# A change to a kernel

A Trainium2 kernel in raw Bass. Each change is traced through the code before it is run; then its result is given, and at the end why.

## The inputs

From the reference program:

~~~python
D_MODEL = 2048
BATCH = 1
SEQ = 256
DEPTH = 2
HEAD_DIM = 128
ATTN_WIDTH = D_MODEL // 2
N_Q_HEADS = ATTN_WIDTH // HEAD_DIM
N_KV_HEADS = max(1, N_Q_HEADS // 4)
GQA_GROUP = N_Q_HEADS // N_KV_HEADS
KV_WIDTH = N_KV_HEADS * HEAD_DIM
WINDOW = 128
BLOCK = 128
GMLP_WIDTH = D_MODEL - ATTN_WIDTH
GMLP_HEAD_DIM = 128
N_GMLP_HEADS = GMLP_WIDTH // GMLP_HEAD_DIM
CHUNK = 128
IN_WIDTH = ATTN_WIDTH + 2 * KV_WIDTH + 2 * GMLP_WIDTH
D_FF = 5632
CONV_WIDTH = 3
ROPE_THETA = 10000.0
EPS = 1e-6
MASK_VALUE = -1e30
DEPTH_2 = 1
CTX_LEN = 256
GRID_W = 64
N_MOD = 6
D_MIX = D_MODEL
HY_W = D_MIX // 2
HY_GROUPS = 8
HY_ORDER = 2
HY_PROJ = (HY_ORDER + 1) * HY_W
HY_CONV = 3
HY_POS_EMB = 33
HY_FILT_H = 64
HY_TARGET = 1e-2
HY_FAST = 0.3
HY_SLOW = 1.5
SSD_W = D_MIX - HY_W
SSD_HEADDIM = 64
SSD_HEADS = SSD_W // SSD_HEADDIM
SSD_GROUPS = 2
SSD_HPG = SSD_HEADS // SSD_GROUPS
SSD_STATE = 128
SSD_CONV = 3
SSD_CHUNK = 128
SSD_XBC = SSD_W + 2 * SSD_GROUPS * SSD_STATE
def setup_inputs(seed=0):
    out = dict(first_inputs(seed))
    for name, value in second_inputs(seed + 1).items():
        if name != "x":
            out[name + "_2"] = value
    return out
def setup_inputs(seed=0):
    import zlib
    import numpy as np
    out = dict(_drawn_inputs(seed))
    spreads = {}
    factors = {'norm1_g': 3.058,
     'q_norm_g': 8.0,
     'k_norm_g': 8.0,
     'sink': 8.0,
     'sgu_ln_g': 8.0,
     'sgu_ln_b': 8.0,
     'b_s': 7.067,
     'attn_out_g': 5.664,
     'sgu_out_g': 5.943,
     'norm2_g': 5.311,
     'conv_b': 8.0,
     'ctx_2': 6.403,
     'c_ctx_2': 8.0,
     'norm1_w_2': 11.172,
     'hy_conv_b_2': 37.171,
     'filt_freq_2': 2.672,
     'hy_norm_w_2': 56.856,
     'ssd_conv_b_2': 64.0,
     'ssd_d_2': 64.0,
     'ssd_norm_w_2': 56.0,
     'norm2_w_2': 11.215}
    for name, (base, spread) in spreads.items():
        noise = np.random.default_rng([zlib.crc32(name.encode()), seed]).standard_normal(out[name].shape)
        drawn = base * np.exp(spread * noise) if base else spread * noise
        out[name] = jnp.asarray(drawn.astype(out[name].dtype))
    for name, factor in factors.items():
        out[name] = (out[name] * factor).astype(out[name].dtype)
    return out
~~~

## The kernel

This version passes the check below. Parts that the changes do not touch are left out, as marked.

~~~python
import math
import numpy as np
D, TOK, TT, P = 2048, 256, 2, 128
KT = D // P
CH = 512
NS = 4
HD, NQ, NKV = 128, 8, 2
DFF = 5632
FT = DFF // P
NPAIR = DFF // CH
EPS = 1e-6
HYW = SSW = 1024
HY_EMB, HY_HID = 33, 64
NH, PH = 16, 64
# ... lines 15 to 43 left out
def program(nc, t, out):
# ... lines 45 to 49 left out
    ds = bass.ds
    base = [(nc.sbuf_base + 31) // 32 * 32]
    def sb(name, shape, dtype=F32, at=None):
        size = 4 * int(np.prod(shape[1:]))
        if at is None:
            at = base[0]
            base[0] = at + (size + 31) // 32 * 32
        return nc.alloc_sbuf_tensor_at(name, shape, dtype, offset=at), at
# ... lines 58 to 69 stand in the diff
    band, at_band = sb("band_sb", [P, TT, TOK])
    one, zero = sbt("one", [P, 1]), sbt("zero", [P, 1])
    table, at_table = sb("table", [P, 408])
    staged = sbt("staged", [P, 5, P])
    mod = sbt("mod", [P, 96, 2])
    b_ada = sbt("b_ada_sb", [P, 96])
    silu_c = sbt("silu_c", [P, 2, KT])
# ... lines 77 to 97 left out
    ss2, rstd2 = sbt("ss2", [P, 2, 16]), sbt("rstd2", [P, 2, 16])
    in_h, U = sb("in_h", [P, KT, TOK], F32R)
    in_l = sbt("in_l", [P, KT, TOK], F32R)
# ... lines 101 to 148 left out
    at = lambda kb: U + int(kb * 1024)
# ... lines 150 to 164 left out
    hy = [sbt(f"hy{i}", [P, TT, HYW], at=at(64 + 8 * i)) for i in range(3)]
    xs = [sbt(f"xs_{n}", [P, TT, SSW], at=at(88 + 8 * i)) for i, n in enumerate(("x", "ctx"))]
# ... lines 167 to 172 left out
    dt_raw, dt_abs, dt_exp, dt_w, dt_w2, dt_q, dt_relu, dt_v, dt_da, dt_cum, dt_wc = dtn
    xw = [sbt(f"xw{i}", [P, TT, SSW], at=at(72 + 8 * i)) for i in range(2)]
    xdt = [sbt(f"xdt{i}", [P, TT, SSW], at=at(32 + 8 * i)) for i in range(2)]
    off_t = [sbt(f"off_t{i}", [P, CH], at=at(60 + 2 * i)) for i in range(2)]
    dlh = [sbt(f"dlh{i}", [P, 2, 3 * P], at=at(3 * i)) for i in range(2)]
    decays = [sbt(f"decays{i}", [P, 2, 3 * P], at=at(6 + 3 * i)) for i in range(2)]
    cbm = sbt("cbm", [P, 2, 2, 3 * P], at=at(12))
    h_sum = sbt("h_sum", [P, TT, HYW], at=at(0))
    h_0 = sbt("h_0", [P, TT, HYW], at=at(8))
# ... lines 182 to 193 stand in the diff
    hdn = [sbt("hdn0", [HY_HID, TOK], at=at(86)), sbt("hdn1", [HY_HID, TOK], at=at(112))]
    feats = sbt("feats_sb", [HY_EMB, TOK], at=at(112))
    g_rows = [sbt(f"g_rows{i}", [P, D], at=at(96 + 8 * i)) for i in range(2)]
    g_diag = sbt("g_diag", [P, 4, P], at=at_junk2)
    hid_h = sbt("hid_h", [P, KT, TOK], F32R, at(32))
    hid_l = sbt("hid_l", [P, KT, TOK], F32R, at(48))
# ... lines 200 to 203 left out
    masks = sbt("masks_sb", [P, 5, P], at=at_cos)
# ... lines 205 to 207 left out
    ps = lambda n: nc.alloc_psum_tensor(n, [P, CH], F32)
    acc = [[ps(f"acc{p}{i}") for i in range(TT)] for p in range(2)]
    tb = [ps(f"turn{i}") for i in range(2)]
# ... lines 211 to 213 left out
    w_hi = [sem(f"w_hi{s}") for s in range(NS)]
    w_lo = [sem(f"w_lo{s}") for s in range(NS)]
    w_free = [sem(f"w_free{s}") for s in range(NS)]
    acc_free = [sem(f"acc_free{p}") for p in range(2)]
    t_full = [sem(f"t_full{b}") for b in range(2)]
    t_free = [sem(f"t_free{b}") for b in range(2)]
# ... lines 220 to 222 left out
    stat, rstd = sem("stat"), sem("rstd")
# ... lines 224 to 235 left out
    idft_in, fnorm_in, x_up = sem("idft_in"), sem("fnorm_in"), sem("x_up")
    decay_in, fw3_in = sem("decay_in"), sem("fw3_in")
    mt_used, y_done = sem("mt_used"), sem("y_done")
# ... lines 239 to 241 left out
    xw_s, dlh_s, mt_s = sem("xw_s"), sem("dlh_s"), sem("mt_s")
    side_full = [sem(f"side_full{b}") for b in range(2)]
    side_free = [sem(f"side_free{b}") for b in range(2)]
    gate2_s, ssd_sq, mix_s = sem("gate2_s"), sem("ssd_sq"), sem("mix_s")
    sin_arg, sin_s, filt_s, filtered = sem("sin_arg"), sem("sin_s"), sem("filt_s"), sem("filtered")
    yf_s, conv_s, gdiag_s = sem("yf_s"), sem("conv_s"), sem("gdiag_s")
# ... lines 248 to 255 left out
    UL = U_UP + 4 * NPAIR
# ... lines 257 to 267 left out
    def rows(w, r0, n, c0, width=CH):
        return w[ds(r0, n * P), ds(c0, width)].rearrange("(k p) n -> p k n", p=P)
# ... lines 270 to 274 left out
    def layer_rows(name, l, n):
        return t[name][ds(l, 1)].rearrange("o (r p) -> (o r) p", p=P)
    W_X, W_H, W_Z = 3 * HYW, 0, 3 * HYW + SSW + 512 + 32
    CHUNKS = [(W_X, 24, CH), (W_X + CH, 28, CH), (W_X + 2 * CH, 32, 256), (W_X + 3 * CH, None, 32)]
    CHUNKS += [(W_H + c * CH, 4 * c, 0) for c in range(6)] + [(W_Z + c * CH, None, 0) for c in range(2)]
    DT = 3
# ... lines 281 to 287 stand in the diff
        return [(FIRST[j] + i, q) for i, q in enumerate([0] if j == DT else range(4) if j < SHARED else (0, 1, None, 2, 3))]
    def ring(n, q=0):
        return n % NS, q * 8 + (R2 + n // NS)
    def numbered(names, first):
        return {n: (i % 2, first + i // 2) for i, n in enumerate(names)}
# ... lines 293 to 298 left out
    for n in list(range(3)) + list(HY_CH):
        streams = "xc" if n < 3 else "x"
# ... lines 301 to 307 left out
    UNITS = numbered(order, UL + 2)
# ... lines 309 to 337 left out
    w_in_b, w_out_b = t["w_in_2"][0], t["w_out_2"][0]
    w1_b, w2_b = t["w_mlp1_2"][0], t["w_mlp2_2"][0]
    V_N1, V_N2, V_HY, V_SSD, V_CB, V_CW = 0, 16, 32, 40, 48, 84
# ... lines 341 to 351 left out
    def _(sp):
        def piece(src, s, r, n=4):
# ... lines 354 to 359 left out
        for r0, n, src in ((0, 16, t["c_2"][0]), (16, 16, t["c_ctx_2"])):
# ... lines 361 to 363 left out
        with sp.Fori(0, 2) as l:
# ... lines 365 to 375 left out
            for c, col in enumerate(IN_COLS):
                for s in range(NS):
                    piece(rows(w_in2, l * D + s * CH, 4, col), s, rnd(l, R_IN + c))
                if c == 0:
                    for dst, src in (
                        (gqk[:, 0], t["q_norm_g"][ds(l, 1)]), (gqk[:, 1], t["k_norm_g"][ds(l, 1)]),
                    ):
                        sp.dma_start(dst, src.rearrange("o (h d) -> o h d", h=2).to_broadcast([P, 2, 64])).then_inc(params, 16)
                    for dst, name, n in ((sink, "sink", NQ), (ln_g, "sgu_ln_g", 1024), (ln_b, "sgu_ln_b", 1024)):
                        sp.dma_start(dst[:], t[name][ds(l, 1)].to_broadcast([P, n])).then_inc(params, 16)
                    sp.wait_ge(x_sq, 16)
                    sp.dma_start(ws_raw[:], t["w_s"][ds(l, 1)].rearrange("o h p q -> p (o h) q")).then_inc(params, 16)
# ... lines 388 to 398 left out
        sp.wait_ge(t_full[0], unit(1, U_TAB)[1])
        sp.wait_ge(t_full[1], unit(1, U_TAB + 1)[1])
# ... lines 401 to 407 left out
        sp.dma_start(dt_b[:], t["dt_bias_2"].rearrange("o d h -> o (d h)").to_broadcast([P, 32])).then_inc(params2, 16)
        sp.dma_start(a_log[:], t["a_log_2"].rearrange("o d h -> o (d h)").to_broadcast([P, 32])).then_inc(params2, 16)
        sp.dma_start(d_res[:], t["ssd_d_2"].to_broadcast([P, NH])).then_inc(params2, 16)
# ... lines 411 to 415 left out
        sp.dma_start(masks[:], t["masks"]).then_inc(params2, 16)
        sp.dma_start(fw1[:], t["filt_w1_2"][0]).then_inc(filt_in, 16)
        sp.dma_start(fw2[:], t["filt_w2_2"][0]).then_inc(filt_in, 16)
        def piece2(n, src):
            s, r = ring(n)
            piece(src, s, r)
        for j, (col, _, _) in enumerate(CHUNKS):
            if j == DT:
                s, r = ring(FIRST[j])
                sp.wait_ge(w_free[s], r)
                sp.dma_start(dt_view(raw[s]), w_in_b[:, col:col + 32].rearrange("(k p) n -> p k n", p=P)).then_inc(w_loaded[s], 16)
                for u in ("tab", "tab2"):
                    sp.wait_ge(t_free[UNITS[u][0]], UNITS[u][1] + 1)
                sp.dma_start(dft[:], t["dft"]).then_inc(filt_in, 16)
                sp.dma_start(feats[:], t["feats"]).then_inc(filt_in, 16)
                continue
            for n, s in pieces_of(j):
                if s is None:
                    i, k = ADA2[n]
# ... lines 435 to 452 stand in the diff
            for n in range(32):
                c, k = n // NS % 4, n % NS
                if n < 16:
                    src = rows(w1_b, k * CH, 4, q * D + c * CH)
                else:
                    src = rows(w2_b, q * D + k * CH, 4, c * CH)
# ... lines 459 to 465 left out
    def _(pool):
        def root(k, dst, src, width):
            pool.wait_ge(stat, k)
            nc.gpsimd.tensor_tensor(dst, src, nhalf[:, 0:width], ALU.pow).then_inc(rstd, 1)
        def ctx_sums(i):
            m = pool.snap(i * KT)
            for k in range(KT):
# ... lines 473 to 476 left out
                if k == 0:
                    nc.gpsimd.tensor_tensor(ada_sum[1][:], ada_term[0][:], zero[:].to_broadcast([P, CH]), ALU.add).then_inc(term_used, 1)
# ... lines 479 to 505 left out
    def _(act_):
# ... lines 507 to 509 left out
        def gained_hi(l, u0, kt0, n, col):
            for i in range(n // 2):
                b, k = unit(l, u0 + i)
                act_.wait_ge(t_full[b], k)
                for j in range(2):
                    kt = 2 * i + j
# ... lines 516 to 721 left out
        def split_hi2(n, q=0):
            s, r = ring(n, q)
            act_.wait_ge(w_loaded[s], r * 16)
            if n == FIRST[DT]:
                nc.scalar.activation(dt_view(hi[s]), dt_view(raw[s]), ACT.Copy).then_inc(w_hi[s], 1)
            else:
                nc.scalar.activation(hi[s][:], raw[s][:], ACT.Copy).then_inc(w_hi[s], 1)
# ... lines 729 to 755 left out
        for u, at_, n in (("tab", V_N1, V_CW), ("tab2", V_CW, 108)):
# ... lines 757 to 761 left out
        for j in range(12):
            for n, s in pieces_of(j):
# ... lines 764 to 792 left out
                if (j, s) in ((SHARED + 3, 2), (SHARED + 4, 0)):
                    i = j - SHARED - 3
                    act_.wait_ge(sin_arg, i + 1)
                    nc.scalar.activation(hdn[i][:], hdn_a[:], ACT.Sin).then_inc(sin_s, 1)
            if j == DT:
                continue
            sl, r = ring(pieces_of(j)[-1][0])
            act_.wait_ge(w_free[sl], r + 1)
            for st_ in ("xc" if j < SHARED else "x"):
                p, k = USES["in", j, st_]
                for i in range(TT):
# ... lines 804 to 806 left out
                    else:
                        cols = 256 if (j, st_) == (2, "c") else CH
                        a = nc.scalar.activation(conv_buffers(j, st_)[0][:, i, 0:cols], acc[p][i][:, 0:cols], ACT.Copy)
                a.then_inc(acc_free[p], 1)
        for g in range(2):
            with act_.Fori(0, 4) as hp:
                for m in range(2):
                    h = act_.snap(hp * 2 + (8 * g + m))
                    for d in range(2):
                        b, k = UNITS["E", 0, d]
                        if d == 0:
                            act_.wait_ge(mt_used, h + 1)
                        act_.wait_ge(t_full[b], h + k)
                        nc.scalar.activation(decays[m][:, d], tb[b][:, 0:3 * P], ACT.Exp).then_inc(t_free[b], 1)
        act_.wait_ge(gate2_s, 1)
        for i in range(TT):
# ... lines 823 to 829 stand in the diff
                a = nc.scalar.activation(g_diag[:, f], ident[:], ACT.Copy, scale=mod[:, kt + f, 0:1])
            a.then_inc(gdiag_s, 1)
            b, k = UNITS["g", i]
# ... lines 833 to 838 stand in the diff
                for f in range(2):
                    kt = 2 * i + f
                    a = nc.scalar.activation(in_h[:, kt0 + kt], tb[b][:, f * TOK:(f + 1) * TOK], ACT.Copy, scale=table2[:, col + kt:col + kt + 1])
                a.then_inc(part2_hi, 1)
        def x_squares2(count, c):
# ... lines 844 to 853 stand in the diff
            xq = None if last else 0
            for n in range(32):
                if not (last and n >= 30):
                    s = (MLP0 + n + 2) % NS
                    r = ring(MLP0 + n + 2, q)[1]
                    act_.wait_ge(w_loaded[s], r * 16)
                    nc.scalar.activation(hi[s][:], raw[s][:], ACT.Copy).then_inc(w_hi[s], 1)
                if n % NS == 1 and 1 <= n // NS <= 4:
                    c = n // NS - 1
                    for u in range(2):
                        act_.wait_ge(t_full[u], kq + (MLP_U + c))
                        nc.scalar.activation(hid_h[:, 4 * c + 2 * u:4 * c + 2 * u + 2].rearrange("p k n -> p (k n)"), tb[u][:], ACT.Copy).then_inc(hid_hi, 1)
                if n < 16 and n % NS == 3:
                    p = n // NS % 2
                    act_.wait_ge(w_free[(MLP0 + n) % NS], ring(MLP0 + n, q)[1] + 1)
# ... lines 869 to 877 left out
    def _(dve):
        def split_lo(s, r, n=4):
            dve.wait_ge(w_hi[s], r)
            nc.vector.tensor_tensor(lo[s][:, 0:n], raw[s][:, 0:n], hi[s][:, 0:n].bitcast(F32), ALU.subtract).then_inc(w_lo[s], 1)
        def gained_lo(l, u0, kt0, n, col, h0):
            for i in range(n // 2):
                b, k = unit(l, u0 + i)
                dve.wait_ge(part_hi, l * 48 + (h0 + 2 * i + 2))
                for j in range(2):
                    kt = 2 * i + j
# ... lines 888 to 891 left out
        def normalise(l, k, sq):
# ... lines 893 to 896 left out
            dve.wait_ge(rstd, l * 7 + k)
            for i in range(TT):
                nc.vector.tensor_scalar(x_diag[:, i], ident[:], x_rstd[:, i:i + 1], None, ALU.mult).then_inc(xn_ready, 1)
        def modulate(i):
            dve.wait_ge(ada_post, i + 1)
            nc.vector.tensor_tensor(mod[:, ds(i * 4, 4)], side[0][:, 0:8].rearrange("p (f c) -> p f c", c=2),
                                    b_ada[:, ds(i * 4, 4)].unsqueeze(2).to_broadcast([P, 4, 2]), ALU.add).then_inc(ada_mod, 1)
# ... lines 904 to 931 left out
        with dve.Fori(0, 2) as l:
# ... lines 933 to 935 left out
            def head_sums(heads, n, at, scale, bias):
                ss = head_ss[:, at:at + TT * n]
                nc.vector.tensor_tensor(squares[:, :, 0:n], qk[:, :, heads:heads + n], qk[:, :, heads:heads + n], ALU.mult)
                dve.drain()
                nc.vector.tensor_reduce(ss.rearrange("p (t h) -> p t h", t=TT), squares[:, :, 0:n], X_AXIS, ALU.add)
                dve.drain()
                return nc.vector.tensor_scalar(ss, ss, scale, bias, ALU.mult, ALU.add)
# ... lines 943 to 1159 left out
        def split_lo2(n):
            s, r = ring(n)
            dve.wait_ge(w_hi[s], r)
            v = dt_view if n == FIRST[DT] else lambda w: w[:]
            nc.vector.tensor_tensor(v(lo[s]), v(raw[s]), v(hi[s]).bitcast(F32), ALU.subtract).then_inc(w_lo[s], 1)
# ... lines 1165 to 1175 left out
        def whole(names, full, low, high, which, shift, done):
# ... lines 1177 to 1180 left out
            for i, u in enumerate(names):
                b, k = UNITS[u]
                dve.wait_ge(t_full[b], k)
                for f in range(2):
                    kt = 2 * i + f
# ... lines 1186 to 1209 left out
        def step_widths():
            sl, r = ring(FIRST[DT])
# ... lines 1212 to 1253 left out
        for m, (kt, c, v) in enumerate(((16, 0, V_N1), (16, 1, V_N1), (64, 0, V_N2))):
# ... lines 1255 to 1283 left out
        for j in range(12):
            for n, s in pieces_of(j):
                if n + 2 in ADA2:
                    i, q = ADA2[n + 2]
                    sl, r = ring(n + 2)
                    dve.wait_ge(w_loaded[sl], r * 16)
                    c_sums(ada_last[i - 22], raw[sl], 4 * q, 4).then_inc(w_hi[sl], 1)
                    dve.drain().then_inc(w_lo[sl], 1)
                    dve.sem_inc(w_free[sl], 1)
# ... lines 1293 to 1308 left out
                if (j, s) == (SHARED + 1, 3):
# ... lines 1310 to 1312 left out
                    for d in range(2):
                        nc.vector.tensor_tensor(by_head(xw[d]), by_head(xs[1]), per_head(dt_wc[:, 0:2, d * NH:(d + 1) * NH]), ALU.mult).then_inc(xw_s, 1)
# ... lines 1315 to 1324 left out
        LE, GT, ONES, LT, GE = range(5)
        for g in range(2):
            dve.wait_ge(side_full[g], SIDE[g]["CB"] + 1)
            for d, blocks in enumerate((((0, 0, LE), (0, 1, None), (1, 1, LE)), ((1, 0, None), (1, 1, GE), (0, 0, GE)))):
                for n, (si, li, m) in enumerate(blocks):
                    o = cbm[:, g, d, n * P:(n + 1) * P]
                    src = side[g][:, si * TOK + li * P:si * TOK + (li + 1) * P]
                    if m is None:
                        a = nc.vector.tensor_copy(o, src)
# ... lines 1334 to 1355 stand in the diff
                for d in range(2):
                    dve.wait_ge(side_full[d], SIDE[d]["off", g, i] + 1)
                    nc.vector.tensor_tensor(off_t[d][:].rearrange("p (h w) -> p h w", w=PH), side[d][:].rearrange("p (h w) -> p h w", w=PH),
                                            dt_cum[:, i, d * NH + 8 * g:d * NH + 8 * g + 8].unsqueeze(2).to_broadcast([P, 8, PH]), ALU.mult).then_inc(side_free[d], 1)
                for d in range(2):
                    dve.drain()
                    nc.vector.tensor_tensor(xs[0][:, i, ch], xs[0][:, i, ch], off_t[d][:], ALU.add)
# ... lines 1363 to 1367 left out
        nc.vector.tensor_tensor(xs[0][:], xs[0][:], zg[:], ALU.mult).then_inc(gate2_s, 1)
        dve.wait_ge(ssd_sq, 1)
        nc.vector.tensor_scalar(ss2[:, 0, 0:4], ss2[:, 0, 0:4], 1.0 / 512, EPS, ALU.mult, ALU.add).then_inc(stat, 1)
        dve.wait_ge(rstd, 17)
        y_groups = xs[0][:].rearrange("p t (g w) -> p (t g) w", w=CH)
        nc.vector.tensor_tensor(y_groups, y_groups, rstd2[:, 0, 0:4].unsqueeze(2).to_broadcast([P, 4, CH]), ALU.mult).then_inc(mix_s, 1)
        dve.wait_ge(decay_in, 16)
        for o in range(2):
# ... lines 1376 to 1395 left out
            nc.vector.scalar_tensor_tensor(h_0[:], h_1[:], -1.0, h_0[:], ALU.mult, ALU.max).then_inc(filtered, 1)
# ... lines 1397 to 1403 left out
            for c in range(2):
                ch = slice(c * CH, (c + 1) * CH)
                dve.wait_ge(filt_s, 6 * o + 4 + c + 1)
                for m in range(2):
# ... lines 1408 to 1414 stand in the diff
                ch = slice(c * CH, (c + 1) * CH)
                dve.wait_ge(filt_s, 12 + 2 * o + c + 1)
                for m, (zi, zj) in enumerate(((0, 1), (1, 0))):
                    for ft in range(TT):
                        nc.vector.tensor_tensor(Yf[c][m][:, ft], acc[zi][ft][:], K[o][0][:, ft, ch], ALU.mult)
                        a = nc.vector.tensor_tensor(Yt[ft][:], acc[zj][ft][:], K[o][1][:, ft, ch], ALU.mult)
# ... lines 1421 to 1429 left out
            for c in range(2):
# ... lines 1431 to 1438 left out
                nc.vector.tensor_tensor(hy[0][:, :, ch], hy_t[:], hy[1 + o][:, :, ch], ALU.mult).then_inc(conv_s, 1)
                dve.drain()
        nc.vector.tensor_tensor(hy_sq[:], hy[0][:], hy[0][:], ALU.mult)
        dve.drain()
# ... lines 1443 to 1452 stand in the diff
                for f in range(2):
                    kt = 2 * i + f
# ... lines 1455 to 1460 stand in the diff
                a = nc.vector.tensor_tensor(res_t[p][:, i], acc[p][i][:], g_rows[g][:, ch], ALU.mult)
# ... lines 1462 to 1473 stand in the diff
        def hidden(q, last):
            hq = 8 * q if last else dve.snap(q * 8)
            aq = 4 * q if last else dve.snap(q * 4)
            for n in range(32):
                if not (last and n >= 30):
                    s = (MLP0 + n + 2) % NS
                    r = ring(MLP0 + n + 2, q)[1]
                    dve.wait_ge(w_hi[s], r)
                    nc.vector.tensor_tensor(lo[s][:], raw[s][:], hi[s][:].bitcast(F32), ALU.subtract).then_inc(w_lo[s], 1)
# ... lines 1483 to 1489 left out
                if n % NS == 3:
                    c, p = n // NS % 4, n // NS % 2
                    if n >= 16:
                        dve.wait_ge(w_free[(MLP0 + n) % NS], ring(MLP0 + n, q)[1] + 1)
# ... lines 1494 to 1507 left out
    def _(pe):
        def product(p, s, r, ah_, al_, k0, n, ktn):
            pe.wait_ge(w_lo[s], r)
            for k in range(n):
                kt = k0 + k
                for i in range(TT):
                    tok = slice(i * P, (i + 1) * P)
# ... lines 1515 to 1517 left out
            last.then_inc(w_free[s], 1)
        def ada_total(i):
            pe.wait_ge(ada_mod, i + 1)
            pe.wait_ge(a_used, i * ADA_PIECES + (ADA_PIECES + 2))
            pe.wait_ge(term_used, i * KT + (KT + 2))
# ... lines 1523 to 1535 left out
        def turn_normed1(l, u0):
            for u in range(KT // 2):
                b, k = unit(l, u0 + u)
                pe.wait_ge(t_free[b], k)
                for i in range(4):
                    kt, j = 2 * u + i // 2, i % 2
# ... lines 1542 to 1548 left out
        with pe.Fori(0, 2) as l:
# ... lines 1550 to 1655 left out
            def turn_chunk(j, c):
                pe.wait_ge(acc_free[c], l * AL[c] + j * 2 + (reads[c] + 2))
                for u in range(2):
# ... lines 1659 to 1663 left out
                    last.then_inc(t_full[u], 1)
# ... lines 1665 to 1687 left out
                    ada_total(l * NPAIR + (NPAIR - 1))
            reads[0] += 2 * NPAIR
            reads[1] += 2 * NPAIR
            with pe.Fori(1, 4) as c:
                r = pe.snap(rnd(l, R_DN) + c * 3)
# ... lines 1693 to 1699 stand in the diff
            wh, wl = (dt_view(hi[s]), dt_view(lo[s])) if dt else (hi[s], lo[s])
            for p, h_, l_, cols in streams:
                for k in range(KT if dt else 4):
                    kt = k0 + k
# ... lines 1704 to 1712 stand in the diff
            pe.wait_ge(acc_free[p], k)
            return p
        def read(use):
            p, k = USES[use]
            pe.wait_ge(acc_free[p], k + 1)
        def fill(u):
            b, k = UNITS[u]
            pe.wait_ge(t_free[b], k)
            return b
        def emptied(u):
            b, k = UNITS[u]
            pe.wait_ge(t_free[b], k + 1)
# ... lines 1725 to 1729 left out
        def turn2(u, blocks, to=None):
# ... lines 1731 to 1736 left out
            last.then_inc(t_full[b], 1)
# ... lines 1738 to 1755 left out
        LE, GT, ONES, LT, GE = range(5)
        def running_sums():
            o = fill_side(0, "cum")
            pe.wait_ge(da_s, 1)
            for m in range(2):
                near = ((LE, GE), (GT, LT))[m]
                for i in range(TT):
                    for d in range(2):
                        at_ = 64 * m + 32 * i + NH * d
                        other = (i == 1) == ((m == 0) == (d == 0))
                        col = lambda k: dt_da[:, 2 * m + k, d * NH:(d + 1) * NH]
# ... lines 1767 to 1777 left out
        def last_total(i):
            sl, r = ring(max(n for n in ADA2 if ADA2[n][0] == i))
            o = fill_side(0, ("ada", i))
            pe.wait_ge(w_free[sl], r + 1)
# ... lines 1782 to 1794 left out
        for j in range(12):
            cols = CHUNKS[j][2]
            streams = [(take(("in", j, "x")), in_h, in_l, 32 if j == DT else CH)]
            if j < SHARED:
                streams.append((take(("in", j, "c")), hc_h, hc_l, cols))
            for n, s in pieces_of(j):
# ... lines 1801 to 1817 left out
                if j == SHARED + 3 and s % 2 == 1:
                    b = fill(f"f{s // 2 + 1}")
                    if s == 1:
                        pe.wait_ge(filt_in, 16 * 8)
                        last = nc.tensor.matmul(tb[b][0:HY_HID, 0:TOK], fw1[:], feats[:], start=True, stop=True)
                    else:
                        pe.wait_ge(sin_s, 1)
                        last = nc.tensor.matmul(tb[b][0:HY_HID, 0:TOK], fw2[:], hdn[0][:], start=True, stop=True)
                    last.then_inc(t_full[b], 1)
        last_total(23)
        pe.wait_ge(bc_s, 1)
        for g in range(2):
            o = fill_side(g, "CB")
# ... lines 1831 to 1864 stand in the diff
                for d in range(2):
# ... lines 1866 to 1877 stand in the diff
                ps_ = fill_side(c, ("norm", o))
                for tt in range(TT):
                    last = nc.tensor.matmul(ps_[:], masks[:, ONES], h_0[:, tt, c * CH:(c + 1) * CH], start=(tt == 0), stop=(tt == 1))
                last.then_inc(side_full[c], 1)
            for c in range(2):
                for m, src in enumerate((h_sum, h_1)):
                    p = take(("K", o, c, m))
                    for ft in range(TT):
                        for tt in range(TT):
                            last = nc.tensor.matmul(acc[m][ft][:], dft[:, m, tt, ft * P:(ft + 1) * P], src[:, tt, c * CH:(c + 1) * CH], start=(tt == 0), stop=(tt == 1))
                last.then_inc(filt_s, 1)
        def spread_gate(i):
# ... lines 1890 to 1893 left out
            last.then_inc(t_full[b], 1)
        pe.wait_ge(idft_in, 32)
        for o in range(2):
            for c in range(2):
                if o > 0:
                    pe.wait_ge(conv_s, c + 1)
# ... lines 1900 to 1907 left out
            for c in range(2):
                pe.wait_ge(yf_s, 2 * o + c + 1)
                for i in range(TT):
                    o_ = fill_side(i, ("conv", o, c))
                    for m in range(2):
# ... lines 1913 to 1928 stand in the diff
        def hidden(q, last_q):
            aq = 4 * q if last_q else pe.snap(q * 4)
            def turn_hidden(c):
                p = c % 2
                pe.wait_ge(hid_sq, aq + (c + 1))
                for u in range(2):
                    pe.wait_ge(t_free[u], aq + (MLP_U + c))
                    for f in range(2 * u, 2 * u + 2):
                        for i in range(TT):
                            at_ = (f % 2) * TOK + i * P
                            last = nc.tensor.transpose(tb[u][:, at_:at_ + P], y2[p][:, i, f * P:(f + 1) * P], ident[:])
                    last.then_inc(t_full[u], 1)
# ... lines 1941 to 1975 left out
~~~

## The check

Each version is built for the chip and then run in the instruction-level simulator with its race detector on. The run must end, and the outputs must be finite and agree with the reference within bounds. A version can fail by a data race, a semaphore race, a deadlock, NaN or inf, wrong values, a read of memory that it has not written, or a refusal by the build. The simulator fills memory that was never written with NaN and refuses most reads of bytes that still belong to an earlier tile. The race detector takes semaphore waits and drains, with what follows from them, as order. Queue order serves between TensorE's matmuls and transposes, except in the row-tile case below; on another engine it does not order a compute instruction's write after an earlier compute instruction's read, whatever the distance. It also counts as data races, when nothing orders them, two engines on one PSUM bank and 32-partition quadrant, reads included; two matmuls from different row tiles of one tiling mode into one bank and quadrant; and two Pool instructions in which different Q7 cores both read or both write the same 16 partitions, the cores being counted from each operand's start partition. A wait on an engine's compute instruction covers its earlier compute instructions. Most reads of SBUF or PSUM bytes last written under another tensor's name are refused, padding included.

## Change 1, to the kernel above

~~~diff
--- before.py
+++ after.py
@@ -58,12 +58,15 @@
     def sbt(name, shape, dtype=F32, at=None):
         return sb(name, shape, dtype, at)[0]
     x_sb = sbt("x_sb", [P, TT, D])
-    raw, lo, hi = [], [], []
+    raw, lo, hi, at_raw, at_hi = [], [], [], [], []
     for s in range(NS):
         r, at = sb(f"w_raw{s}", [P, 4, CH])
         raw.append(r)
+        at_raw.append(at)
         lo.append(sbt(f"w_lo{s}", [P, 4, CH], F32R, at))
-        hi.append(sbt(f"w_hi{s}", [P, 4, CH], F32R))
+        r, at = sb(f"w_hi{s}", [P, 4, CH], F32R)
+        hi.append(r)
+        at_hi.append(at)
     ident = sbt("ident_sb", [P, P])
     cos, at_cos = sb("cos_sb", [P, TT, 64])
     sin = sbt("sin_sb", [P, TT, 2, 64])
@@ -182,12 +185,9 @@
     h_1 = sbt("h_1", [P, TT, HYW], at=at(16))
     r_norm = sbt("r_norm", [P, HYW], at=at(8))
     decay = sbt("decay_sb", [P, TT, HYW], at=at(24))
-    fw3 = sbt("fw3", [HY_HID, 4 * HYW], at=at(96))
     K = [[sbt(f"K{o}{i}", [P, TT, HYW], at=at(32 + 16 * o + 8 * i)) for i in range(2)] for o in range(2)]
     Yf = [[sbt(f"Yf{c}{i}", [P, TT, CH], at=at(8 * c + 4 * i)) for i in range(2)] for c in range(2)]
     Yt = [sbt(f"Yt{i}", [P, CH], at=at(28 + 2 * i)) for i in range(2)]
-    hy_b = sbt("hy_b", [P, 2, HYW], at=at(16))
-    idft = sbt("idft_sb", [P, 2, TT, TOK], at=at(24))
     hy_t = sbt("hy_t", [P, TT, CH], at=at(28))
     hy_sq = sbt("hy_sq", [P, TT, HYW], at=at(0))
     hdn_a, hdn_n = sbt("hdn_a", [HY_HID, TOK], at=at(84)), sbt("hdn_n", [HY_HID, TOK], at=at(85))
@@ -281,7 +281,14 @@
     SHARED = 4
     FIRST = [0, 4, 8, 12] + [13 + 5 * c for c in range(8)]
     OUT0 = FIRST[-1] + 5
+    OUT = [(0, 2), (0, 3), (1, 2), (1, 3), (0, 0), (0, 1), (1, 0), (1, 1)] + [(c, k) for c in (2, 3) for k in range(4)]
+    OUT_FIRST = [min(n for n in range(16) if OUT[n][0] == c) for c in range(4)]
+    OUT_LAST = [max(n for n in range(16) if OUT[n][0] == c) for c in range(4)]
     MLP0 = OUT0 + 16
+    s_hyb, s_fw = (OUT0 + 2) % NS, (OUT0 + 3) % NS
+    hy_b = sbt("hy_b", [P, 2, HYW], at=at_raw[s_hyb])
+    fw3 = [sbt(f"fw3_{o}", [HY_HID, 2 * HYW], at=(at_raw, at_hi)[o][s_fw]) for o in range(2)]
+    idft = sbt("idft_sb", [P, 2, TT, TOK], at=at_hi[s_hyb])
     R2 = rnd(2, 0)
     ADA2 = {FIRST[j] + 2: (22 + (j - SHARED) // 4, (j - SHARED) % 4) for j in range(SHARED, 12)}
     def pieces_of(j):
@@ -435,18 +442,22 @@
                     piece2(n, rows(w_ada2, k * CH, 4, i * CH))
                 else:
                     piece2(n, rows(w_in_b, s * CH, 4, col))
-        for s in range(NS):
-            piece2(OUT0 + s, rows(w_out_b, s * CH, 4, 0))
-        sp.wait_ge(w_free[ring(OUT0 - 1)[0]], ring(OUT0 - 1)[1] + 1)
+        def out_piece(n):
+            c, k = OUT[n]
+            piece2(OUT0 + n, rows(w_out_b, k * CH, 4, c * CH))
+        for n in range(2):
+            out_piece(n)
+        sp.wait_ge(w_free[ring(OUT0 + 2)[0]], ring(OUT0 + 2)[1])
+        sp.dma_start(hy_b[:], t["hy_bias_2"].rearrange("o a n -> o (a n)").to_broadcast([P, 2 * HYW]).rearrange("p (a n) -> p a n", a=2)).then_inc(idft_in, 16)
+        sp.wait_ge(w_free[ring(OUT0 + 3)[0]], ring(OUT0 + 3)[1])
         sp.dma_start(decay[:], t["decay"]).then_inc(decay_in, 16)
-        sp.wait_ge(gate2_s, 1)
-        sp.dma_start(fw3[:], t["filt_w3_2"][0]).then_inc(fw3_in, 16)
-        sp.wait_ge(filtered, 3)
+        for o in range(2):
+            sp.dma_start(fw3[o][:], t["filt_w3_2"][0][:, o * 2 * HYW:(o + 1) * 2 * HYW]).then_inc(fw3_in, 16)
         sp.dma_start(idft[:], t["idft"]).then_inc(idft_in, 16)
-        sp.dma_start(hy_b[:], t["hy_bias_2"].rearrange("o a n -> o (a n)").to_broadcast([P, 2 * HYW]).rearrange("p (a n) -> p a n", a=2)).then_inc(idft_in, 16)
-        for n in range(4, 16):
-            piece2(OUT0 + n, rows(w_out_b, (n % NS) * CH, 4, n // NS * CH))
-            if n == 4:
+        sp.wait_ge(conv_s, 4)
+        for n in range(2, 16):
+            out_piece(n)
+            if n == 8:
                 sp.dma_start(f_norm[:], t["final_norm_w_2"].rearrange("(o n) -> o n", o=1).to_broadcast([P, D])).then_inc(fnorm_in, 16)
         with sp.Fori(0, 4) as q:
             r = sp.snap(q * 8 + R2)
@@ -823,7 +834,6 @@
             for g in range(2):
                 square_sum2(xs[0][:, i, g * CH:(g + 1) * CH], ss2[:, 0, 2 * i + g:2 * i + g + 1])
         act_.drain().then_inc(ssd_sq, 1)
-        act_.wait_ge(filtered, 3)
         for i in range(8):
             kt = (32, 80)[i // 4] + 4 * (i % 4)
             for f in range(4):
@@ -833,6 +843,9 @@
             act_.wait_ge(t_full[b], k)
             nc.scalar.activation(g_rows[i // 4][:, (i % 4) * CH:(i % 4 + 1) * CH], tb[b][:], ACT.Copy).then_inc(t_free[b], 1)
         for name, kt0, col in (("ssd", 8, V_SSD), ("hy", 0, V_HY)):
+            if name == "hy":
+                for n in (2, 3):
+                    split_hi2(OUT0 + n)
             for i in range(4):
                 b, k = UNITS[name, i]
                 act_.wait_ge(t_full[b], k)
@@ -844,10 +857,11 @@
             act_.wait_ge(x_up, count)
             for i in range(TT):
                 square_sum2(x_sb[:, i, c * CH:(c + 1) * CH], x_parts[:, i, c:c + 1]).then_inc(x_sq, 1)
-        for c in range(4):
-            for s in range(NS):
-                split_hi2(OUT0 + NS * c + s + 2)
-            x_squares2(c + 1, c)
+        for n in range(16):
+            if n >= 2:
+                split_hi2(OUT0 + n + 2)
+            if n in OUT_LAST:
+                x_squares2(OUT_LAST.index(n) + 1, OUT_LAST.index(n))
         whole_hi([("n2", i) for i in range(8)], in_f, in_h)
         def hidden(q, last):
             kq = q * 4 if last else act_.snap(q * 4)
@@ -1334,22 +1348,29 @@
                     else:
                         a = nc.vector.tensor_tensor(o, src, masks[:, m], ALU.mult)
             a.then_inc(side_free[g], 1)
+        def head_steps(h, m):
+            step = lambda i, d: dt_da[:, i, ds(h + d * NH, 1)]
+            nc.vector.tensor_scalar(dlh[m][:, 0, 0:P], masks[:, GT], step(0, 0), None, ALU.mult)
+            nc.vector.tensor_scalar(dlh[m][:, 0, P:], masks[:, GT:ONES + 1].rearrange("p m q -> p (m q)"), step(1, 0), None, ALU.mult)
+            nc.vector.tensor_scalar(dlh[m][:, 1, 0:P], masks[:, LT], step(1, 1), None, ALU.mult)
+            nc.vector.tensor_scalar(dlh[m][:, 1, P:], masks[:, ONES:LT + 1].rearrange("p m q -> p (m q)"), step(0, 1), None, ALU.mult).then_inc(dlh_s, 1)
+        def head_products(h, g, m):
+            for d in range(2):
+                b, k = UNITS["E", 0, d]
+                dve.wait_ge(t_free[b], h + (k + 1))
+            nc.vector.tensor_tensor(decays[m][:], decays[m][:], cbm[:, g], ALU.mult).then_inc(mt_s, 1)
+        head_steps(0, 0)
         for g in range(2):
-            with dve.Fori(0, 4) as hp:
-                for m in range(2):
-                    h = dve.snap(hp * 2 + (8 * g + m))
-                    step = lambda i, d: dt_da[:, i, ds(h + d * NH, 1)]
-                    nc.vector.tensor_scalar(dlh[m][:, 0, 0:P], masks[:, GT], step(0, 0), None, ALU.mult)
-                    nc.vector.tensor_scalar(dlh[m][:, 0, P:], masks[:, GT:ONES + 1].rearrange("p m q -> p (m q)"), step(1, 0), None, ALU.mult)
-                    nc.vector.tensor_scalar(dlh[m][:, 1, 0:P], masks[:, LT], step(1, 1), None, ALU.mult)
-                    nc.vector.tensor_scalar(dlh[m][:, 1, P:], masks[:, ONES:LT + 1].rearrange("p m q -> p (m q)"), step(0, 1), None, ALU.mult).then_inc(dlh_s, 1)
-                for m in range(2):
-                    h = dve.snap(hp * 2 + (8 * g + m))
-                    dve.drain()
-                    for d in range(2):
-                        b, k = UNITS["E", 0, d]
-                        dve.wait_ge(t_free[b], h + (k + 1))
-                    nc.vector.tensor_tensor(decays[m][:], decays[m][:], cbm[:, g], ALU.mult).then_inc(mt_s, 1)
+            dve.drain()
+            with dve.Fori(0, 4 - g) as hp:
+                head_steps(dve.snap(hp * 2 + (8 * g + 1)), 1)
+                head_products(dve.snap(hp * 2 + 8 * g), g, 0)
+                head_steps(dve.snap(hp * 2 + (8 * g + 2)), 0)
+                head_products(dve.snap(hp * 2 + (8 * g + 1)), g, 1)
+            if g == 1:
+                head_steps(NH - 1, 1)
+                head_products(NH - 2, g, 0)
+                head_products(NH - 1, g, 1)
         for g in range(2):
             for i in range(TT):
                 ch = slice(g * CH, (g + 1) * CH)
@@ -1408,7 +1429,7 @@
                     for ft in range(TT):
                         a = nc.vector.tensor_tensor(K[o][m][:, ft, ch], acc[m][ft][:], r_norm[:, ch], ALU.mult)
                     a.then_inc(acc_free[m], 1)
-        dve.drain().then_inc(filtered, 1)
+        dve.drain()
         dve.wait_ge(idft_in, 32)
         for o in range(2):
             for c in range(2):
@@ -1443,10 +1464,8 @@
         nc.vector.tensor_reduce(ss2[:, 1], hy_sq[:].rearrange("p t (g w) -> p (t g) w", w=P), X_AXIS, ALU.add)
         dve.drain()
         nc.vector.tensor_scalar(ss2[:, 1], ss2[:, 1], 1.0 / P, EPS, ALU.mult, ALU.add).then_inc(stat, 1)
-        dve.wait_ge(rstd, 18)
-        z_groups = hy[0][:].rearrange("p t (g w) -> p (t g) w", w=P)
-        nc.vector.tensor_tensor(z_groups, z_groups, rstd2[:, 1].unsqueeze(2).to_broadcast([P, 16, P]), ALU.mult).then_inc(mix_s, 1)
-        for m, (name, kt0, col) in enumerate((("ssd", 8, V_SSD), ("hy", 0, V_HY))):
+        def mix_low(m):
+            name, kt0, col = (("ssd", 8, V_SSD), ("hy", 0, V_HY))[m]
             for i in range(4):
                 b, _ = UNITS[name, i]
                 dve.wait_ge(part2_hi, 16 + 4 * m + i + 1)
@@ -1455,6 +1474,13 @@
                     a = nc.vector.scalar_tensor_tensor(in_l[:, kt0 + kt], tb[b][:, f * TOK:(f + 1) * TOK], table2[:, col + kt:col + kt + 1],
                                                        in_h[:, kt0 + kt].bitcast(F32), ALU.mult, ALU.subtract)
                 a.then_inc(t_free[b], 1)
+        mix_low(0)
+        dve.wait_ge(rstd, 18)
+        z_groups = hy[0][:].rearrange("p t (g w) -> p (t g) w", w=P)
+        nc.vector.tensor_tensor(z_groups, z_groups, rstd2[:, 1].unsqueeze(2).to_broadcast([P, 16, P]), ALU.mult).then_inc(mix_s, 1)
+        for n in (2, 3):
+            split_lo2(OUT0 + n)
+        mix_low(1)
         def gated_add(g, p, c):
             ch = slice(c * CH, (c + 1) * CH)
             for i in range(TT):
@@ -1462,12 +1488,14 @@
             a.then_inc(acc_free[p], 1)
             dve.drain()
             nc.vector.tensor_tensor(x_sb[:, :, ch], x_sb[:, :, ch], res_t[p][:], ALU.add).then_inc(x_up, 1)
-        for c in range(4):
-            for s in range(NS):
-                split_lo2(OUT0 + NS * c + s + 2)
-            sl, r = ring(OUT0 + NS * c + 3)
-            dve.wait_ge(w_free[sl], r + 1)
-            gated_add(0, c % 2, c)
+        for n in range(16):
+            if n >= 2:
+                split_lo2(OUT0 + n + 2)
+            if n in OUT_LAST:
+                sl, r = ring(OUT0 + n)
+                dve.wait_ge(w_free[sl], r + 1)
+                c = OUT_LAST.index(n)
+                gated_add(0, c % 2, c)
         x_norm(56, 19)
         diagonal(0, x_rstd)
         whole([("n2", i) for i in range(8)], in_f, in_l, in_h, 2, lambda kt: mod[:, 48 + kt, 0:1], 24)
@@ -1693,7 +1721,7 @@
                 pe.wait_ge(acc_free[1], l * AL[1] + c * 2 + (reads[1] - 2))
                 for i in range(12):
                     product(1, i % NS, r + i // NS, ah, al, DN_AT[i], DN_SIZES[i], FT)
-        def product2(n, k0, streams, q=0, ktn=KT):
+        def product2(n, k0, streams, q=0, first=0, final=KT - 1):
             s, r = ring(n, q)
             pe.wait_ge(w_lo[s], r)
             dt = n == FIRST[DT]
@@ -1704,9 +1732,9 @@
                     for i in range(TT):
                         tok = slice(i * P, (i + 1) * P)
                         o = acc[p][i][:, 0:cols]
-                        nc.tensor.matmul(o, h_[:, kt, tok], wh[:, k, 0:cols], start=(kt == 0), stop=False)
+                        nc.tensor.matmul(o, h_[:, kt, tok], wh[:, k, 0:cols], start=(kt == first), stop=False)
                         nc.tensor.matmul(o, h_[:, kt, tok], wl[:, k, 0:cols], start=False, stop=False)
-                        last = nc.tensor.matmul(o, l_[:, kt, tok], wh[:, k, 0:cols], start=False, stop=(kt == ktn - 1))
+                        last = nc.tensor.matmul(o, l_[:, kt, tok], wh[:, k, 0:cols], start=False, stop=(kt == final))
             last.then_inc(w_free[s], 1)
         def take(use):
             p, k = USES[use]
@@ -1831,34 +1859,40 @@
             for i in range(TT):
                 last = nc.tensor.matmul(o[:, i * TOK:(i + 1) * TOK], bcT[:, g, i * P:(i + 1) * P], bcT[:, 2 + g], start=True, stop=True)
             last.then_inc(side_full[g], 1)
+        def head_sums(h, m):
+            pe.wait_ge(dlh_s, h + 1)
+            for d in range(2):
+                b, k = UNITS["E", 0, d]
+                pe.wait_ge(t_free[b], h + k)
+                near, w = (LE, GE)[d], dlh[m]
+                own = ((0, 0), (2 * P, P)) if d == 0 else ((P, 0), (2 * P, 2 * P))
+                across = P if d == 0 else 0
+                for at_, l0 in own:
+                    nc.tensor.matmul(tb[b][:, at_:at_ + P], w[:, d, l0:l0 + P], masks[:, near], start=True, stop=True)
+                part = 2 * P if d == 0 else P
+                nc.tensor.matmul(tb[b][:, across:across + P], w[:, d, 0:P], masks[:, ONES], start=True, stop=False)
+                last = nc.tensor.matmul(tb[b][:, across:across + P], w[:, d, part:part + P], masks[:, near], start=False, stop=True)
+                last.then_inc(t_full[b], 1)
+        def head_outputs(h, g, m, at_):
+            pe.wait_ge(mt_s, h + 1)
+            blk = lambda d, n: decays[m][:, d, n * P:(n + 1) * P]
+            val = lambda d, i: xdt[d][:, i, ds(at_ + g * CH, PH)]
+            for i, terms in enumerate((((0, 0, 0), (1, 0, 1), (1, 2, 0)), ((0, 1, 0), (0, 2, 1), (1, 1, 1)))):
+                for n, (d, blk_n, src) in enumerate(terms):
+                    last = nc.tensor.matmul(acc[g][i][:, ds(at_, PH)], blk(d, blk_n), val(d, src), start=(n == 0), stop=(n == 2))
+            last.then_inc(mt_used, 1)
+        head_sums(0, 0)
         for g in range(2):
             take(("y", g))
-            with pe.Fori(0, 4) as hp:
-                for m in range(2):
-                    h = pe.snap(hp * 2 + (8 * g + m))
-                    pe.wait_ge(dlh_s, h + 1)
-                    for d in range(2):
-                        b, k = UNITS["E", 0, d]
-                        pe.wait_ge(t_free[b], h + k)
-                        near, w = (LE, GE)[d], dlh[m]
-                        own = ((0, 0), (2 * P, P)) if d == 0 else ((P, 0), (2 * P, 2 * P))
-                        across = P if d == 0 else 0
-                        for at_, l0 in own:
-                            nc.tensor.matmul(tb[b][:, at_:at_ + P], w[:, d, l0:l0 + P], masks[:, near], start=True, stop=True)
-                        part = 2 * P if d == 0 else P
-                        nc.tensor.matmul(tb[b][:, across:across + P], w[:, d, 0:P], masks[:, ONES], start=True, stop=False)
-                        last = nc.tensor.matmul(tb[b][:, across:across + P], w[:, d, part:part + P], masks[:, near], start=False, stop=True)
-                        last.then_inc(t_full[b], 1)
-                for m in range(2):
-                    h = pe.snap(hp * 2 + (8 * g + m))
-                    pe.wait_ge(mt_s, h + 1)
-                    at_ = hp * (2 * PH) + m * PH
-                    blk = lambda d, n: decays[m][:, d, n * P:(n + 1) * P]
-                    val = lambda d, i: xdt[d][:, i, ds(at_ + g * CH, PH)]
-                    for i, terms in enumerate((((0, 0, 0), (1, 0, 1), (1, 2, 0)), ((0, 1, 0), (0, 2, 1), (1, 1, 1)))):
-                        for n, (d, blk_n, src) in enumerate(terms):
-                            last = nc.tensor.matmul(acc[g][i][:, ds(at_, PH)], blk(d, blk_n), val(d, src), start=(n == 0), stop=(n == 2))
-                    last.then_inc(mt_used, 1)
+            with pe.Fori(0, 4 - g) as hp:
+                head_sums(pe.snap(hp * 2 + (8 * g + 1)), 1)
+                head_outputs(pe.snap(hp * 2 + 8 * g), g, 0, pe.snap(hp * (2 * PH)))
+                head_sums(pe.snap(hp * 2 + (8 * g + 2)), 0)
+                head_outputs(pe.snap(hp * 2 + (8 * g + 1)), g, 1, pe.snap(hp * (2 * PH) + PH))
+            if g == 1:
+                head_sums(NH - 1, 1)
+                head_outputs(NH - 2, g, 0, 6 * PH)
+                head_outputs(NH - 1, g, 1, 7 * PH)
             nc.tensor.sem_inc(y_done, 1)
         for g in range(2):
             for i in range(TT):
@@ -1866,12 +1900,12 @@
                     o = fill_side(d, ("off", g, i))
                     nc.tensor.matmul(o[:], bcT[:, 2 + g, i * P:(i + 1) * P], states[:, d, g * CH:(g + 1) * CH], start=True, stop=True).then_inc(side_full[d], 1)
         pe.wait_ge(sin_s, 2)
-        pe.wait_ge(fw3_in, 16)
+        pe.wait_ge(fw3_in, 32)
         for o in range(2):
             for i in range(4):
                 p = take(("h", o, i))
                 for tt in range(TT):
-                    last = nc.tensor.matmul(acc[p][tt][:], hdn[1][:, tt * P:(tt + 1) * P], fw3[:, o * 2 * HYW + i * CH:o * 2 * HYW + (i + 1) * CH], start=True, stop=True)
+                    last = nc.tensor.matmul(acc[p][tt][:], hdn[1][:, tt * P:(tt + 1) * P], fw3[o][:, i * CH:(i + 1) * CH], start=True, stop=True)
                 last.then_inc(filt_s, 1)
             pe.wait_ge(filtered, o + 1)
             for c in range(2):
@@ -1913,16 +1947,23 @@
                         for ft in range(TT):
                             last = nc.tensor.matmul(o_[:], idft[:, m, ft, i * P:(i + 1) * P], Yf[c][m][:, ft], start=(m + ft == 0), stop=(m + ft == 2))
                     last.then_inc(side_full[i], 1)
-        for m, (name, src) in enumerate((("ssd", xs[0]), ("hy", hy[0]))):
+        def turn_branch(m):
+            name, src = (("ssd", xs[0]), ("hy", hy[0]))[m]
             pe.wait_ge(mix_s, m + 1)
             for i in range(4):
                 turn2((name, i), [src[:, j, kt * P:(kt + 1) * P] for kt in (2 * i, 2 * i + 1) for j in range(TT)])
-        for i in (2, 3):
-            emptied(("hy", i))
-        for c in range(4):
-            p = take(("out", c))
-            for s in range(NS):
-                product2(OUT0 + NS * c + s, 4 * s, [(p, in_h, in_l, CH)])
+        turn_branch(0)
+        for n, (c, k) in enumerate(OUT):
+            if k == 2 and n < NS:
+                for i in (2, 3):
+                    emptied(("ssd", i))
+            if n == NS:
+                turn_branch(1)
+                for i in (2, 3):
+                    emptied(("hy", i))
+            if n in OUT_FIRST:
+                p = take(("out", c))
+            product2(OUT0 + n, 4 * k, [(c % 2, in_h, in_l, CH)], 0, 4 * OUT[OUT_FIRST[c]][1], 4 * OUT[OUT_LAST[c]][1] + 3)
         pe.wait_ge(diag_s, 3)
         turn_normed("n2", x_sb, 0)
         pe.wait_ge(part2_lo, 24)
~~~

### Trace

1. Hunks in order.
- Allocation: the addresses of `w_raw{s}` and `w_hi{s}` are kept, sizes unchanged. `fw3`, `hy_b` and `idft` leave U.
- `OUT`, `OUT_FIRST`, `OUT_LAST`; `hy_b`, `fw3[0..1]` and `idft` are placed on ring slots.
- SP: two output pieces first, then the loads, `conv_s` 4, then 14 pieces; `f_norm` goes at n == 8.
- ACT: `filtered` wait removed; two splits before "hy"; flat output loop.
- DVE: SSD heads skewed; third `filtered` increment removed; `mix_low` split around the z product; flat output loop.
- PE: `first`/`final` in `product2`; heads skewed; `fw3_in` 32; ssd half of chunks 0 and 1 before the hy turns.

2. Placement. OUT0 = 13+35+5 = 53. s_hyb = 55 % 4 = 3, s_fw = 56 % 4 = 0. A slot is 4*512*4 = 8192 bytes. `hy_b` is 2*1024*4 = 8192 on raw[3]; `idft` is 2*2*256*4 = 4096 on hi[3]; each `fw3` half is 2048*4 = 8192 on raw[0] and hi[0]. All fit, and no two share bytes.

3. Can these DMAs hit a live weight? `ring(55)` is slot 3, round R2+13, and `pieces_of(11)` gives (48,0),(49,1),(50,None),(51,2),(52,3). The last slot-3 piece is 51, the last slot-0 piece 52. The wait on `w_free[3]` at R2+13 needs thirteen uses (3, 7, ..., 51) freed; slot 0 at R2+14 needs piece 52. `last.then_inc(w_free[s], 1)` follows PE's reads, PE waited `w_lo`, DVE waited `w_hi`. So the ACT and DVE accesses are ordered too. For decay, the removed wait was `ring(52)[1] + 1` = R2+14 on slot 0, the same value.

4. Are the borrowed bytes overwritten too early? Pieces 53 and 54 use slots 1 and 2. Pieces 55 and 56 follow `sp.wait_ge(conv_s, 4)`, reached by 2 orders × 2 chunks. That DVE instruction comes after its reads of `hy_b` and after the `side_full` waits on PE's `idft` products; PE's `fw3` products are older on PE. ACT writes hi[3] and hi[0] only after `w_loaded`, so after that wait. raw and hi are then rewritten whole before any read under their own names. The `fw3` operands are 64 partitions against `hdn[1]`'s 64: legal.

5. Counts: `fw3_in` gets two DMAs, 32; `idft_in` still two, 32. `filtered` gets one per order, and PE's waits are 1 and 2. Both printed waits for 3 are gone.

6. What did those waits protect? SP's `gate2_s` guarded U+96, where fw3 no longer lies. ACT's wait kept `g_rows` (U+96..112) off fw3. U+96..104 is also `xs[1]`, read by DVE for `xw` long before `gate2_s`, which ACT waits for above. `g_diag` on junk2 follows `act_.drain()`. Other names on U+104..112 and junk2 are in left-out lines.

7. DVE heads. `head_steps(0, 0)` runs after the `cbm` loop, hence after `side_full[1]`, hence after PE's reads of in_h, whose bytes dlh shares. Group 0: steps 1, products 0, steps 2, products 1, ..., hp=3: steps 7, products 6, steps 8, products 7. Group 1, three trips: steps 9..14, products 8..13; then steps 15, products 14, 15. `dlh_s` reaches h+1 in order.

8. Does steps(h) overwrite dlh[m] under PE? Steps(2) follows products(0), which waited `t_free` of both E units at 0+k+1; ACT freed them after PE's `t_full`, so PE's reads of dlh[0] are over. Steps(3) follows products(1) likewise; the last, steps(15), follows products(13). The per-pair drain is gone: `cbm` is ordered by the drain at each group's start, and `decays` comes from ACT through `t_free`. The next ACT write waits `mt_used` at h+1, behind PE's outputs, behind `mt_s`.

9. Deadlock in the skew? PE: sums 0, sums 1 (needs exp 0), outputs 0 (needs products 0), sums 2 (needs exp 1), outputs 1. DVE gives steps 1 before products 0 and steps 2 before products 1. ACT's exp 2 needs two more in `mt_used` than exp 0, and outputs 0 precedes sums 3, the first to need exp 2. At the seam, sums 8 matches steps 8 in group 0's last trip. The initial `mt_used` value is set in left-out lines; even a start of 1 leaves this sequence moving. The tail uses columns 6*64 and 7*64 of `acc[1]`, correct for heads 14 and 15.

10. Mix phase. in_h is U+0..16 KB, in_l U+16..32 KB. `mix_low(0)` writes U+24..32, shared with `hy_t` and `Yt`; drains after each conv step and around `hy_sq` order DVE's reads before it. ACT's ssd writes to U+8..16 replace `Yf[1]`, but PE turns ssd after its conv products. hy writes to U+0..8 replace `hy_sq`, and need `mix_s` 2, after the drained reduce. The move of `mix_low(0)` ahead of `rstd` 18 needs only `mix_s` 1, `part2_hi` and PE's turns: no cycle.

11. PE's early products. n=0..3 use kt 8..15. `emptied(("ssd", 2))` and `("ssd", 3)` cover both banks, so all four units, ACT's highs through DVE's frees. Product 2 needs lo[3], split by DVE after z and before `mix_low(1)`; ACT splits 55 and 56 before waiting for hy, DVE likewise. Then `turn_branch(1)` needs `mix_s` 2, already given. No circle.

12. Accumulation. OUT_FIRST = [0, 2, 8, 12], OUT_LAST = [5, 7, 11, 15]. Chunks 0 and 1: first 8, final 4*1+3 = 7; chunks 2 and 3: 0 and 15. Is chunk 0's partial sum cleared by chunk 1's start? The Trainium skill's PSUM page says a first matmul clears bits over its own bank × quadrants; `acc[0]` and `acc[1]` hold separate allocations, each tensor one full bank. Closed by `(c % 2, in_h, in_l, CH)`. For other callers the default `final` is KT-1, equal to the old default; left-out calls are not visible.

13. Output loop. Splits before it: 53, 54 by the lookahead, 55, 56 explicitly; in it n=2..15 give 57..70, ending at MLP0+1 as before. DVE n=5 splits 60, waits product 5, adds chunk 0; n=7 chunk 1. PE's take of chunk 2 at n=8 waits only for chunk 0. ACT n=5 waits `x_up` 1 after splitting 60, so PE can reach 7. For `f_norm`, piece n=8 waits on slot 1 for product 4, the first after the hy units are emptied; the former n=4 waited for product 0 in the same place. Equivalent.

14. Weighing. No printed line gives a fault. The riskiest new accesses are `fw3` and `idft` on hi[0] and hi[3], closed by the two `w_free` waits before and `sp.wait_ge(conv_s, 4)` after. What remains is unseen neighbours of `g_rows` and `g_diag`. The forecast is a pass.

Verdict before the run: it passes the check (chance of passing: 86 in 100).

### Result

The version passed the check.

## Why change 1 passed

A near version deadlocked:

~~~text
DeadlockException: Deadlock detected!
simulate(): machine quiescent with 66 timeline(s) still parked — deadlock:
  core 0 I-10783: parked on SemWait { wait: SyncWait { sync_type: semaphore, id: 111, ant_name: Some("w_lo3"), wait_mode: sem_ge_imm, wait_value: Some(104), wait_reg: None }, receive_overhead_ns: 29 }
  core 0 I-10800:
~~~

From that version to this one:

~~~diff
--- before.py
+++ after.py
@@ -844,4 +844,7 @@
             nc.scalar.activation(g_rows[i // 4][:, (i % 4) * CH:(i % 4 + 1) * CH], tb[b][:], ACT.Copy).then_inc(t_free[b], 1)
         for name, kt0, col in (("ssd", 8, V_SSD), ("hy", 0, V_HY)):
+            if name == "hy":
+                for n in (2, 3):
+                    split_hi2(OUT0 + n)
             for i in range(4):
                 b, k = UNITS[name, i]
@@ -856,5 +859,6 @@
                 square_sum2(x_sb[:, i, c * CH:(c + 1) * CH], x_parts[:, i, c:c + 1]).then_inc(x_sq, 1)
         for n in range(16):
-            split_hi2(OUT0 + n + 2)
+            if n >= 2:
+                split_hi2(OUT0 + n + 2)
             if n in OUT_LAST:
                 x_squares2(OUT_LAST.index(n) + 1, OUT_LAST.index(n))
@@ -1475,5 +1479,6 @@
         z_groups = hy[0][:].rearrange("p t (g w) -> p (t g) w", w=P)
         nc.vector.tensor_tensor(z_groups, z_groups, rstd2[:, 1].unsqueeze(2).to_broadcast([P, 16, P]), ALU.mult).then_inc(mix_s, 1)
-        split_lo2(OUT0 + 2)
+        for n in (2, 3):
+            split_lo2(OUT0 + n)
         mix_low(1)
         def gated_add(g, p, c):
@@ -1485,5 +1490,5 @@
             nc.vector.tensor_tensor(x_sb[:, :, ch], x_sb[:, :, ch], res_t[p][:], ALU.add).then_inc(x_up, 1)
         for n in range(16):
-            if n > 0:
+            if n >= 2:
                 split_lo2(OUT0 + n + 2)
             if n in OUT_LAST:
~~~

The place that could break is the early ssd half. PE now runs `product2` for `OUT` entries 0 to 3 before `turn_branch(1)`, so it needs pieces 53 to 56 split while the hy turns have not yet run. Pieces 55 and 56 arrive only after `sp.wait_ge(conv_s, 4)`, late in the block.

In the passing version ACT runs `split_hi2(OUT0 + n)` for 2 and 3 under `if name == "hy":`, before its hy `t_full` waits. DVE runs both `split_lo2` calls before `mix_low(1)`. PE's products 2 and 3 therefore wait on nothing that follows them.

The near version left ACT's splits of 55 and 56 in the output loop, after the hy waits. PE's product of piece 55 waited for `w_lo` of slot 3. DVE's `split_lo2(OUT0 + 2)` waited for ACT's `w_hi`. ACT waited for hy `t_full`, which PE gives only in `turn_branch(1)`, after that product: a circle.

The message shows I-10783 parked on `w_lo3` at 104, likely this product. `ring(55)` is slot 3, round R2 + 13, so R2 would be 91. DVE's split of 56 also stood after `mix_low(1)`, a second circle behind the first; fixing only one of them was not run.

The deciding rule comes from the code: each engine's instruction order together with its waits.

On a chip. No chip run of this version is shown, and a pass in the simulator leaves that open.

The trace in hindsight. The forecast was right. Step 11 decided it: "ACT splits 55 and 56 before waiting for hy, DVE likewise" names the order whose absence deadlocked the near version. No step's conclusion is false. Step 8 calls the removed drain per-pair, but the old loop ran it once for each head; that does not change its conclusion. Step 6 left open the unseen names on U+104..112 and junk2, and step 9 the unseen starting value of `mt_used`. Step 12 could not see other `product2` calls, and step 13's take of chunk 2 rests on unprinted `USES`. The pass shows that none of these failed in this run.

To carry over. When matmuls move ahead of another stage on the same queue, follow each operand's producer chain through every engine and check that no link is queued behind a wait for that stage. Here both the `hi` and the `lo` split had to move, for pieces 55 and 56; pieces 53 and 54 were already split by the lookahead.
